# A change to a kernel

A Trainium2 kernel in Tile for eight cores. Each change is traced through the code before it is run; then its result is given, and at the end why.

## The inputs

From the reference program:

~~~python
D_MODEL = 1024
BATCH = 1
SEQ = 1024
DEPTH = 1
GRID_W = 64
CTX_LEN = 256
EPS = 1e-6
GLA_HEADS = 4
GLA_DK = 64
GLA_DV = 128
GLA_QK = GLA_HEADS * GLA_DK
GLA_V = GLA_HEADS * GLA_DV
GLA_RANK = 16
GLA_TAU = 16.0
GLA_CHUNK = 64
FNET_GROUPS = 4
FNET_GD = 64
FNET_W = FNET_GROUPS * FNET_GD
RG_HEADS = 4
RG_HD = 64
RG_W = RG_HEADS * RG_HD
RG_C = 8.0
CONV_W = 4
CONV_LEFT = 1
MIX_W = GLA_V + FNET_W + RG_W
D_FF = -(-8 * D_MODEL // (3 * 256)) * 256
OFF_K = GLA_QK
OFF_V = OFF_K + GLA_QK
OFF_DEC = OFF_V + GLA_V
OFF_OG = OFF_DEC + 2 * GLA_RANK
OFF_F = OFF_OG + GLA_V
OFF_RX = OFF_F + FNET_W
OFF_RG = OFF_RX + RG_W
N_IN = OFF_RG + RG_W
IN_SPLITS = (OFF_K, OFF_V, OFF_DEC, OFF_OG, OFF_F, OFF_RX, OFF_RG)
kernel_name = 'hybrid_gla_fnet_rglru_prefix_dit'
_drawn_inputs = setup_float32
def setup_float32(seed: int = 0) -> dict:
    key = jax.random.key(0)
    ks = jax.random.split(key, 26)
    D = D_MODEL
    def nrm(k, shape, s):
        return jax.random.normal(k, shape, jnp.float32) * s
    u = jax.random.uniform(ks[19], (DEPTH, 2, RG_W), jnp.float32, 0.9, 0.999)
    p = u ** (1.0 / RG_C)
    rg_lam = jnp.log(p) - jnp.log1p(-p)
    return {
        'x': nrm(ks[0], (BATCH, SEQ, D), 1.0),
        'c': nrm(ks[1], (BATCH, D), 1.0),
        'ctx': nrm(ks[2], (BATCH, CTX_LEN, D), 1.0),
        'c_ctx': nrm(ks[3], (D,), 1.0),
        'w_ada': nrm(ks[4], (DEPTH, D, 6 * D), D ** -0.5),
        'b_ada': nrm(ks[5], (DEPTH, 6 * D), 0.01),
        'g_pre_mix': 1.0 + nrm(ks[6], (DEPTH, D), 0.05),
        'g_post_mix': 1.0 + nrm(ks[7], (DEPTH, D), 0.05),
        'g_pre_ffn': 1.0 + nrm(ks[8], (DEPTH, D), 0.05),
        'g_post_ffn': 1.0 + nrm(ks[9], (DEPTH, D), 0.05),
        'w_in': nrm(ks[10], (DEPTH, D, N_IN), D ** -0.5),
        'w_dec': nrm(ks[11], (DEPTH, 2, GLA_RANK, GLA_QK), GLA_RANK ** -0.5),
        'b_dec': nrm(ks[12], (DEPTH, 2, GLA_QK), 0.1),
        'g_gla': 1.0 + nrm(ks[13], (DEPTH, GLA_DV), 0.05),
        'w_conv': nrm(ks[14], (DEPTH, CONV_W, RG_W), CONV_W ** -0.5),
        'b_conv': nrm(ks[15], (DEPTH, RG_W), 0.01),
        'w_rg_a': nrm(ks[16], (DEPTH, 2, RG_HEADS, RG_HD, RG_HD), RG_HD ** -0.5),
        'b_rg_a': nrm(ks[17], (DEPTH, 2, RG_W), 0.01),
        'w_rg_x': nrm(ks[18], (DEPTH, 2, RG_HEADS, RG_HD, RG_HD), RG_HD ** -0.5),
        'b_rg_x': nrm(ks[20], (DEPTH, 2, RG_W), 0.01),
        'rg_lam': rg_lam,
        'w_out': nrm(ks[21], (DEPTH, MIX_W, D), MIX_W ** -0.5),
        'w_ffn_gate': nrm(ks[22], (DEPTH, D, D_FF), D ** -0.5),
        'w_ffn_up': nrm(ks[23], (DEPTH, D, D_FF), D ** -0.5),
        'w_ffn_down': nrm(ks[24], (DEPTH, D_FF, D), D_FF ** -0.5),
    }
def setup_float32(seed=0):
    import zlib
    import numpy as np
    out = dict(_drawn_inputs(seed))
    spreads = {}
    factors = {'ctx': 2.971,
     'b_ada': 2.997,
     'b_dec': 6.745,
     'g_gla': 8.0,
     'b_conv': 5.612,
     'b_rg_a': 64.0,
     'b_rg_x': 64.0}
    for name, (base, spread) in spreads.items():
        noise = np.random.default_rng([zlib.crc32(name.encode()), seed]).standard_normal(out[name].shape)
        drawn = base * np.exp(spread * noise) if base else spread * noise
        out[name] = jnp.asarray(drawn.astype(out[name].dtype))
    for name, factor in factors.items():
        out[name] = (out[name] * factor).astype(out[name].dtype)
    return out
def setup_inputs():
    return {k: jnp.asarray(v).astype(jnp.bfloat16) for k, v in setup_float32(0).items()}
~~~

## The kernel

This version passes the check below.

~~~python
import numpy as np
import ml_dtypes
from concourse import mybir
import concourse.bass as bass
from concourse.libnrt import PhysicalAddress, get_dma_mask_from_physical, logical_to_physical_core_id
DBG = None
BF = mybir.dt.bfloat16
F32 = mybir.dt.float32
U8 = mybir.dt.uint8
AF = mybir.ActivationFunctionType
OP = mybir.AluOpType
AB = ("core_a", "core_b")
GRP = [list(range(8))]
EPS = 1e-6
C_PM, C_ID, C_UI, C_UO, C_WI, C_WO, C_ON, C_CS, C_I2, C_SEL, C_N = 0, 128, 256, 386, 516, 644, 772, 900, 1028, 1156, 1162
def input_shard_spec():
    return {
        "x": (None, "hbm", None),
        "w_dec": (None, None, None, AB),
        "b_dec": (None, None, AB),
        "w_conv": (None, None, AB),
        "b_conv": (None, AB),
        "w_rg_a": (None, None, AB, None, None),
        "w_rg_x": (None, None, AB, None, None),
        "b_rg_a": (None, None, AB),
        "b_rg_x": (None, None, AB),
        "rg_lam": (None, None, AB),
    }
def const_tables():
    c = np.zeros((2, 128, C_N), np.float64)
    t = np.arange(128)[:, None]
    i = np.arange(128)[None, :]
    for half in range(2):
        a = c[half]
        eye = np.eye(128)
        a[:, C_PM:C_PM + 128] = eye[::-1] if half else eye
        a[:, C_ID:C_ID + 128] = eye
        lo, hi = (t <= 63) * 1.0, (t >= 64) * 1.0
        a[:, C_UI:C_UI + 128] = -((t <= i) * 1.0 - lo) / 16
        a[:, C_UI + 128:C_UI + 129] = -lo / 16
        a[:, C_UI + 129] = -1 / 16
        a[:, C_UO:C_UO + 128] = -((t >= i) * 1.0 - hi) / 16
        a[:, C_UO + 128:C_UO + 129] = -hi / 16
        a[:, C_UO + 129] = -1 / 16
        a[:, C_WI:C_WI + 128] = -1.0 * (t > i) / 16
        a[:, C_WO:C_WO + 128] = -1.0 * (t < i) / 16
        a[:, C_ON:C_ON + 128] = 1 / 128.0
        k = np.arange(64)
        ang = 2 * np.pi * np.outer(k, k) / 64
        a[64:, C_CS:C_CS + 64] = np.cos(ang) / 8
        a[64:, C_CS + 64:C_CS + 128] = np.sin(ang) / 8
        a[:64, C_I2:C_I2 + 64] = np.eye(64)
        a[:64, C_I2 + 64:C_I2 + 128] = np.eye(64)
        for o in range(5):
            j = o - 1 if half == 0 else 3 - o
            if 0 <= j < 4:
                a[j, C_SEL + o] = 1
        a[4, C_SEL + 5] = 1
    m = np.zeros((128, 256), np.uint8)
    m[:, :128] = t <= i
    m[:, 128:] = t >= i
    d = np.zeros((8, 128, 16, 128))
    p = np.arange(128)[:, None]
    for r in range(8):
        half, h = r & 1, r >> 1
        tok = 128 * (7 - h if half else h) + np.arange(128)[None, :]
        for hf in range(2):
            for tt in range(4):
                s = 128 * tt + p
                s = 1023 - s if hf else s
                ang = 2 * np.pi * ((s * tok) % 1024) / 1024
                d[r, :, hf * 8 + tt * 2] = np.cos(ang) / 32
                d[r, :, hf * 8 + tt * 2 + 1] = -np.sin(ang) / 32
    bf = ml_dtypes.bfloat16
    return c.astype(bf), m, d.reshape(8, 128, 2048).astype(bf)
class Mem:
    def __init__(self, pool, size):
        self.pool, self.size, self.live = pool, size, []
    def __call__(self, name, shape, dtype, s0, s1, at=None):
        n = int(np.prod(shape[1:])) * {BF: 2, F32: 4, U8: 1}[dtype]
        n = (n + 63) // 64 * 64
        off = 0
        for o, m, a, b in sorted(self.live):
            if a <= s1 and s0 <= b and off < o + m and o < off + n:
                off = o + m
        if at is not None:
            off = at
        assert off + n <= self.size, (name, off, n)
        self.live.append((off, n, s0, s1))
        return self.pool.tile(shape, dtype, name=name, tag=name, offset=off)
def kernel(tc, ins, outs):
    nc = tc.nc
    out = outs[0]
    V, S, G, PE, SP = nc.vector, nc.scalar, nc.gpsimd, nc.tensor, nc.sync
    def act(o, i, f, scale=1.0, bias=0.0, **kw):
        S.activation(o, i, f, bias=bias, scale=scale, **kw)
    def dbg(name, ap):
        if DBG is not None:
            DBG(nc, name, ap)
    with tc.sbuf_pool(name="sb", bufs=1) as pool, tc.psum_pool(name="pp", bufs=8) as pp:
        T = Mem(pool, 192 * 1024 - 2048)
        def ps(shape, dtype=F32, name="ps"):
            return pp.tile(shape, dtype, name=name, tag="ps")
        def nosync(a, b):
            tc.add_manual_dep(a.ins, b.ins.name, mybir.DependencyInfo(mybir.DependencyClass.NoSync, mybir.DependencyReason.DATA), reason="order")
        def sync(a, b):
            tc.add_manual_dep(a.ins, b.ins.name, mybir.DependencyInfo(mybir.DependencyClass.Sync, mybir.DependencyReason.DATA), reason="paced")
        rows = T("rows", [26, 128], BF, 0, 1)
        rows2 = T("rows2", [29, 128], BF, 0, 2)
        SP.dma_start(out=rows[0:8, :], in_=ins["c"][0, :].rearrange("(a p) -> a p", p=128))
        SP.dma_start(out=rows[8:16, :], in_=ins["c_ctx"][:].rearrange("(a p) -> a p", p=128))
        psp = SP.partition_id()
        pac = S.partition_id()
        S.preload_act_table_set("natural_log_exp_and_others")
        pgp = G.partition_id()
        pdv = V.partition_id()
        cnp, mnp, dnp = const_tables()
        cdr = nc.inline_tensor(cnp, name="ctab")
        mdr = nc.inline_tensor(mnp, name="mtab")
        ddr = nc.inline_tensor(dnp, name="dtab")
        wgu = [[T(f"w{j}{b}", [128, 8, 256], BF, 0, 7) for b in range(7)] for j in "gu"]
        wo = [T(f"wo{k}", [128, 1024], BF, 0, 6) for k in range(6)]
        wor = [T(f"wor{k}", [64, 1024], BF, 0, 6) for k in range(4)]
        ct = T("ct", [128, C_N], BF, 0, 9)
        mt = T("mt", [128, 256], U8, 0, 4)
        dt_ = T("dt", [128, 16, 128], BF, 0, 6)
        cst = T("cst", [128, 4], F32, 0, 9)
        ones1 = T("ones1", [1, 128], BF, 0, 9)
        wa1 = T("wa1", [128, 8, 256], BF, 0, 1)
        xt = [T(f"xt{t}", [128, 1024], BF, 0, 1) for t in range(6)]
        wi = T("wi", [128, 8, 736], BF, 0, 3)
        hsp = psp % 2
        hsq = psp // 2
        S.dma_start(out=ct[:], in_=cdr[bass.ds(pac % 2, 1), :, :].rearrange("a p f -> p (a f)"))
        S.dma_start(out=rows[16:18, :], in_=ins["b_ada"][0, bass.ds(pac * 256, 256)].rearrange("(a p) -> a p", p=128))
        S.dma_start(out=rows[18:26, :], in_=ins["g_pre_mix"][0, :].rearrange("(a p) -> a p", p=128))
        S.dma_start(out=mt[:], in_=mdr[:, :])
        def load_x(t):
            SP.dma_start(out=xt[2 + t][:], in_=ins["x"][0, bass.ds((hsp * (3 - 2 * t) + t) * 128, 128), :])
        def load_c(t):
            load_slow(xt[t][:], ins["ctx"][0, bass.ds((hsp * (1 - 2 * t) + t) * 128, 128), :])
        paced = []
        def load_slow(o, i, depth=3):
            d = SP.dma_start(out=o, in_=i)
            if len(paced) >= depth:
                sync(d, paced[-depth])
            paced.append(d)
        def load_w(o, n, base, st):
            src = ins["w_in"][0, :, base:base + n] if st == 0 else ins["w_in"][0, :, bass.ds(hsq * st + base, n)]
            load_slow(wi[:, :, o:o + n], src.rearrange("(k p) f -> p k f", p=128))
        load_x(0)
        load_x(1)
        SP.dma_start(out=wa1[:], in_=ins["w_ada"][0, :, bass.ds(psp * 256, 256)].rearrange("(k p) f -> p k f", p=128))
        load_x(2)
        load_x(3)
        load_c(0)
        load_c(1)
        load_w(512, 64, 1824, 64)
        load_w(576, 32, 1024, 0)
        load_w(608, 64, 2080, 64)
        load_w(672, 64, 1568, 64)
        load_w(192, 64, 256, 64)
        load_w(256, 128, 512, 128)
        load_w(0, 64, 0, 64)
        load_w(384, 128, 1056, 128)
        SP.dma_start(out=rows2[0:8, :], in_=ins["g_pre_ffn"][0, :].rearrange("(a p) -> a p", p=128))
        SP.dma_start(out=rows2[8:9, :], in_=ins["g_gla"][:, :])
        SP.dma_start(out=rows2[9:13, :], in_=ins["b_ada"][0, bass.ds(psp * 512 + 2048, 512)].rearrange("(a p) -> a p", p=128))
        SP.dma_start(out=rows2[13:21, :], in_=ins["g_post_mix"][0, :].rearrange("(a p) -> a p", p=128))
        SP.dma_start(out=rows2[21:29, :], in_=ins["g_post_ffn"][0, :].rearrange("(a p) -> a p", p=128))
        dn = T("dn", [97, 2, 64], BF, 0, 1)
        dw = T("dw", [97, 2, 64], BF, 0, 3)
        rgn = T("rgn", [64, 2, 2, 64], BF, 0, 1)
        rgw = T("rgw", [64, 2, 2, 64], BF, 0, 3)
        bn = T("bn", [1, 3, 2, 64], BF, 0, 1)
        bw = T("bw", [1, 3, 2, 64], BF, 0, 2)
        wcn = T("wcn", [5, 64], BF, 0, 1)
        G.memset(dn[64:97, :, :], 0.0)
        G.memset(cst[:, 0:1], 1.0)
        G.memset(cst[:, 1:2], EPS)
        G.memset(cst[:, 2:3], 1.0 + 2.0 ** -22)
        G.memset(cst[:, 3:4], float(np.log(0.5)))
        G.memset(ones1[:], 1.0)
        one_c, eps_c, tiny_c, lnh_c = cst[:, 0:1], cst[:, 1:2], cst[:, 2:3], cst[:, 3:4]
        G.dma_start(out=wcn[0:4, :], in_=ins["w_conv"][0, :, :])
        G.dma_start(out=wcn[4:5, :], in_=ins["b_conv"][:, :])
        G.dma_start(out=dn[64:80, 0, :], in_=ins["w_dec"][0, 0, :, :])
        G.dma_start(out=dn[80:96, 1, :], in_=ins["w_dec"][0, 1, :, :])
        G.dma_start(out=dn[96:97, :, :], in_=ins["b_dec"][:, :, :])
        G.dma_start(out=rgn[:, 0, :, :], in_=ins["w_rg_a"][0, :, 0, :, :].rearrange("d i o -> i d o"))
        G.dma_start(out=rgn[:, 1, :, :], in_=ins["w_rg_x"][0, :, 0, :, :].rearrange("d i o -> i d o"))
        lr = T("lr", [97, 768], BF, 0, 4)
        G.memset(lr[96:97, :], 1.0)
        G.dma_start(out=bn[:, 0, :, :], in_=ins["b_rg_a"][:, :, :])
        G.dma_start(out=bn[:, 1, :, :], in_=ins["b_rg_x"][:, :, :])
        G.dma_start(out=bn[:, 2, :, :], in_=ins["rg_lam"][:, :, :])
        wa2 = T("wa2", [128, 8, 512], BF, 0, 2)
        for q in range(2):
            load_slow(wa2[:, 4 * q:4 * q + 4, :],
                      ins["w_ada"][0, 512 * q:512 * q + 512, bass.ds(psp * 512 + 2048, 512)].rearrange("(k p) f -> p k f", p=128))
        for q in range(2):
            load_slow(dt_[:, 8 * q:8 * q + 8, :].rearrange("p a b -> p (a b)"),
                      ddr[bass.ds(psp, 1), :, 1024 * q:1024 * q + 1024].rearrange("a p f -> p (a f)"))
        xo = T("xo", [128, 1024], BF, 0, 6)
        osp = (hsq * (hsp * 2 + 1) + hsp * 3) % 4
        load_slow(xo[:], ins["x"][0, bass.ds(osp * 128, 128), :])
        for k in (4, 5, 0, 1, 2, 3):
            load_slow(wo[k][:], ins["w_out"][0, 128 * k:128 * k + 128, :])
        for k in range(4):
            load_slow(wor[k][:], ins["w_out"][0, 768 + 64 * k:832 + 64 * k, :])
        def load_ffn(b):
            for j, n in enumerate(("w_ffn_gate", "w_ffn_up")):
                for q in range(2):
                    load_slow(wgu[j][b][:, 4 * q:4 * q + 4, :],
                              ins[n][0, 512 * q:512 * q + 512, 256 * b:256 * b + 256].rearrange("(k p) f -> p k f", p=128))
        for b in range(7):
            load_ffn(b)
        pm, idn = ct[:, C_PM:C_PM + 128], ct[:, C_ID:C_ID + 128]
        def bcast(o, i, pat, kind):
            with tc.collective(replica_groups=GRP, shared_outs=[o], sems=1) as cc:
                (r,) = cc.sems
                inc = cc.remote_dma_broadcast_einops(o, i, remote_sem=r, **{kind: pat})
                cc.wait_inc(r, inc, acquire=[o])
        ET = mybir.EngineType
        with tc.manual_schedule(engines={ET.PE, ET.Activation, ET.DVE, ET.Pool}):
            rx = T("rx", [64, 8, 68], BF, 0, 3)
            rxc = T("rxc", [64, 260], BF, 0, 3)
            am = T("am", [128, 2, 4, 128], BF, 2, 4)
            G.memset(rx[:], 0.0)
            G.memset(rxc[:], 0.0)
            pr = ps([128, 26], BF)
            PE.transpose(pr[:], rows[:], idn[0:26, 0:26])
            ptp = ps([128, 6])
            for d in range(2):
                PE.matmul(ptp[64 * d:64 * d + 64, :], wcn[:], ct[0:5, C_SEL:C_SEL + 6], start=True, stop=True, skip_group_check=True)
            prm1 = T("prm1", [128, 26], F32, 0, 2)
            V.tensor_copy(prm1[:], pr[:])
            sgm = T("sgm", [128, 16], F32, 0, 1)
            scb = T("scb", [128, 2, 8], BF, 0, 3)
            V.tensor_scalar(sgm[:], prm1[:, 0:16], -1.0, 40.0, OP.mult, OP.min)
            act(sgm[:], sgm[:], AF.Exp)
            V.tensor_scalar(sgm[:], sgm[:], 1.0, None, OP.add)
            V.reciprocal(sgm[:], sgm[:])
            V.tensor_tensor(scb[:].rearrange("p a b -> p (a b)"), sgm[:], prm1[:, 0:16], OP.mult)
            tp = T("tp", [128, 6], F32, 0, 3)
            V.tensor_copy(tp[:], ptp[:])
            pm1 = ps([128, 2, 2])
            for b in range(2):
                for k in range(8):
                    PE.matmul(pm1[:, b, :], wa1[:, k, b * 128:b * 128 + 128], scb[:, :, k], start=(k == 0), stop=(k == 7),
                              skip_group_check=True)
            hT = T("hT", [128, 8, 768], BF, 1, 3)
            junk = T("junk", [128, 1024], BF, 1, 1)
            junk2 = T("junk2", [128, 1024], BF, 1, 1)
            mm1 = T("mm1", [128, 2, 2], F32, 0, 1)
            ev1 = T("ev1", [128, 8, 4], F32, 0, 2)
            dg = T("dg", [64, 5, 128], BF, 1, 3)
            sst = {t0: T(f"ss{t0}", [128, 4], F32, 1, 1) for t0 in (2, 4, 0)}
            def squares(t0):
                act(junk[:], xt[t0][:], AF.Square, accum_out=sst[t0][:, 0:1])
                V.scalar_tensor_tensor(junk2[:], xt[t0 + 1][:], 1.0, xt[t0 + 1][:], OP.mult, OP.mult, accum_out=sst[t0][:, 1:2])
            def scales(t0):
                ss = sst[t0]
                act(ss[:, 2:4], ss[:, 0:2], AF.Ln, scale=1.0 / 1024, bias=eps_c)
                act(ss[:, 2:4], ss[:, 2:4], AF.Exp, scale=-0.5)
                for t in (t0, t0 + 1):
                    V.tensor_scalar(xt[t][:], xt[t][:], ss[:, 2 + t - t0:3 + t - t0], None, OP.mult)
            squares(2)
            for b in range(2):
                V.tensor_scalar(mm1[:, b, :], pm1[:, b, :], prm1[:, 16 + b:17 + b], None, OP.add)
            bcast(ev1[:], mm1[:].rearrange("p a b -> p (a b)"), "R p f -> S p R f", "repeat")
            scales(2)
            for o in range(5):
                act(dg[:, o, :], ct[0:64, C_I2:C_I2 + 128], AF.Copy, scale=tp[0:64, o:o + 1])
            squares(4)
            scales(4)
            squares(0)
            scales(0)
            mod1 = ev1[:].rearrange("p r (b c) -> p (r b) c", c=2)
            g1 = T("g1", [128, 8, 2], F32, 1, 2)
            V.tensor_scalar(g1[:], mod1[:, 8:16, :], 1.0, None, OP.add)
            V.tensor_tensor(g1[:], g1[:], prm1[:, 18:26].unsqueeze(2).to_broadcast([128, 8, 2]), OP.mult)
            hdv = pdv % 2
            hgp = pgp % 2
            for d in range(2):
                sel = bass.ds(hgp, 1) if d == 0 else bass.ds(1 - hgp, 1)
                G.tensor_scalar(dw[64:97, d:d + 1, :], dn[64:97, sel, :], -1.0, None, OP.mult)
                G.tensor_copy(rgw[:, :, d:d + 1, :], rgn[:, :, sel, :])
                G.tensor_copy(bw[:, :, d:d + 1, :], bn[:, :, sel, :])
            ym = T("ym", [128, 4, 2, 256], BF, 2, 5)
            sc = T("sc", [128, 4, 128], BF, 2, 4)
            G.memset(am[:], 0.0)
            G.memset(ym[64:128, :, :, 128:256], 0.0)
            G.memset(sc[64:128, 3, :], 0.0)
            G.tensor_copy(wi[:, :, 64:128], wi[:, :, 0:64])
            G.tensor_copy(wi[:, :, 128:192], wi[:, :, 192:256])
            def evac(k, px, lo, c):
                if (k + c) % 2:
                    act(hT[:, k, lo[0]:lo[1]], px, AF.Identity, scale=g1[:, k, c:c + 1], bias=mod1[:, k, c:c + 1])
                else:
                    V.tensor_scalar(hT[:, k, lo[0]:lo[1]], px, g1[:, k, c:c + 1], mod1[:, k, c:c + 1], OP.mult, OP.add)
            for k2 in range(4):
                px = ps([128, 2, 512], BF)
                for q in range(2):
                    for t in range(4):
                        PE.transpose(px[:, q, t * 128:t * 128 + 128], xt[2 + t][:, (2 * k2 + q) * 128:(2 * k2 + q) * 128 + 128], pm)
                for q in range(2):
                    evac(2 * k2 + q, px[:, q, :], (256, 768), 0)
            for k4 in range(2):
                px = ps([128, 4, 256], BF)
                for q in range(4):
                    for t in range(2):
                        PE.transpose(px[:, q, t * 128:t * 128 + 128], xt[t][:, (4 * k4 + q) * 128:(4 * k4 + q) * 128 + 128], pm)
                for q in range(4):
                    evac(4 * k4 + q, px[:, q, :], (0, 256), 1)
            dbg("hT", hT[:])
            def proj(o, m, lo, n):
                p = ps([128, n])
                for k in range(8):
                    PE.matmul(p[0:m, :], wi[:, k, o:o + m], hT[:, k, lo:lo + n], start=(k == 0), stop=(k == 7))
                return p
            def proj_kv(t2):
                p = ps([128, 2, 192])
                for w in range(2):
                    t = 2 * t2 + w
                    for k in range(8):
                        PE.matmul(p[:, w, :], hT[:, k, t * 128:t * 128 + 128], wi[:, k, 192:384], start=(k == 0), stop=(k == 7),
                                  skip_group_check=True)
                return p
            kv = T("kv", [128, 6, 192], BF, 2, 4)
            rgf = T("rgf", [128, 512], BF, 2, 4)
            po = proj(512, 96, 256, 512)
            act(rx[:, :, 2:66], po[0:64, :].rearrange("p (a b) -> p a b", b=64), AF.Copy)
            V.tensor_copy(lr[64:96, 256:768], po[64:96, :])
            pc = proj(512, 96, 0, 256)
            act(rxc[:, 2:258], pc[0:64, :], AF.Copy)
            V.tensor_copy(lr[64:96, 0:256], pc[64:96, :])
            pb = ps([128, 3])
            for j in range(3):
                PE.matmul(pb[:, j:j + 1], bw[:, j, :, :].rearrange("p a b -> p (a b)"), ones1[:, 0:1], start=True, stop=True,
                          skip_group_check=True)
            rc = T("rc", [128, 3], F32, 1, 3)
            pp2 = proj(608, 128, 256, 512)
            pl = ps([128, 4, 128])
            plc = ps([128, 2, 64])
            for t in (2, 3, 4, 5, 0, 1):
                o = plc[:, t, :] if t < 2 else pl[:, t - 2, :]
                w = dw[64:97, 0, :] if t < 2 else dw[64:97, :, :].rearrange("p a b -> p (a b)")
                PE.matmul(o, lr[64:97, t * 128:t * 128 + 128], w, start=True, stop=True, skip_group_check=True)
            y0 = T("y0", [128, 640], F32, 3, 3)
            sp = T("sp", [128, 640], BF, 3, 3)
            plf, plcf = pl[:].rearrange("p a b -> p (a b)"), plc[:].rearrange("p a b -> p (a b)")
            V.tensor_scalar(y0[:, 128:640], plf, 40.0, None, OP.min)
            V.tensor_scalar(y0[:, 0:128], plcf, 40.0, None, OP.min)
            act(y0[:], y0[:], AF.Exp)
            pu, puc = ps([128, 512]), ps([128, 256])
            for o in range(5):
                PE.matmul(pu[:], dg[:, o, :], rx[0:64, :, o:o + 64], start=(o == 0), stop=(o == 4))
            for o in range(5):
                PE.matmul(puc[:], dg[:, o, :], rxc[:, o:o + 256], start=(o == 0), stop=(o == 4))
            V.tensor_copy(rgf[:], pp2[:])
            V.tensor_copy(rc[:], pb[:])
            kk = T("kk", [128, 4], F32, 1, 3)
            V.tensor_scalar(kk[:, 2:3], rc[:, 2:3], -1.0, None, OP.mult)
            V.tensor_scalar(kk[:, 0:1], kk[:, 2:3], 40.0, None, OP.min)
            V.tensor_scalar(rc[:, 0:2], rc[:, 0:2], 0.5, None, OP.mult)
            act(y0[:], y0[:], AF.Ln, bias=one_c)
            u = T("u", [128, 768], BF, 2, 3)
            act(u[:, 256:768], pu[:], AF.Identity, bias=tp[:, 5:6])
            V.tensor_scalar(u[:, 0:256], puc[:], tp[:, 5:6], None, OP.add)
            act(kk[:, 0:1], kk[:, 0:1], AF.Exp)
            act(kk[:, 0:1], kk[:, 0:1], AF.Ln, bias=one_c)
            V.tensor_tensor(sp[:, 128:640], y0[:, 128:640], plf, OP.max)
            V.tensor_tensor(sp[:, 0:128], y0[:, 0:128], plcf, OP.max)
            V.tensor_tensor(kk[:, 0:1], kk[:, 0:1], kk[:, 2:3], OP.max)
            V.tensor_scalar(kk[:, 1:2], kk[:, 0:1], -8.0, None, OP.mult)
            V.tensor_scalar(kk[:, 2:3], kk[:, 0:1], -4.0, None, OP.mult)
            spc = sp[:, 0:128].rearrange("p (a b) -> p a b", b=64)
            spo = sp[:, 128:640].rearrange("p (a d b) -> p a d b", d=2, b=64)
            pf = ps([128, 4, 128])
            for t in range(4):
                PE.matmul(pf[:, t, :], rgf[64:128, t * 128:t * 128 + 128], ct[64:128, C_CS:C_CS + 128], start=True, stop=True,
                          skip_group_check=True)
            fc = T("fc", [128, 512], BF, 3, 4)
            V.tensor_copy(fc[:], pf[:].rearrange("p a b -> p (a b)"))
            evf = T("evf", [128, 8, 512], BF, 3, 5)
            bcast(evf[:], fc[:], "R p f -> S p R f", "repeat")
            S.preload_act_table_set("exp_and_others")
            th = T("th", [128, 2, 768], F32, 2, 3)
            aa = T("aa", [128, 768], F32, 2, 3.5)
            a2 = T("a2", [128, 768], F32, 2, 3)
            bx = T("bx", [128, 768], F32, 2, 3.5)
            hi = T("hi", [64, 768], F32, 2, 4)
            ho = T("ho", [64, 512], F32, 3, 4)
            ap = T("ap", [64, 512], F32, 3, 4)
            msg = T("msg", [64, 129], F32, 3, 4)
            for j in range(2):
                for lo, n in ((256, 512), (0, 256)):
                    p = ps([128, n])
                    PE.matmul(p[:], rgw[:, j, :, :].rearrange("p a b -> p (a b)"), u[0:64, lo:lo + n], start=True, stop=True)
                    act(th[:, j, lo:lo + n], p[:], AF.Tanh, scale=0.5, bias=rc[:, j:j + 1])
            p23 = proj_kv(1)
            pw = ps([128, 4, 2, 64])
            pwc = ps([128, 2, 64])
            PE.matmul(pw[:, :, 0, :], ct[:, C_WI:C_WI + 128], spo[:, :, 0, :], start=True, stop=True, skip_group_check=True)
            PE.matmul(pw[:, :, 1, :], ct[:, C_WO:C_WO + 128], spo[:, :, 1, :], start=True, stop=True, skip_group_check=True)
            PE.matmul(pwc[:], ct[:, C_WI:C_WI + 128], spc, start=True, stop=True)
            pex = ps([128, 6, 2])
            for t in range(2):
                PE.matmul(pex[0:64, t, :], spc[:, t, :], ct[:, C_UI + 128:C_UI + 130], start=True, stop=True, skip_group_check=True)
            for d, c0 in ((0, C_UI), (1, C_UO)):
                for t in range(4):
                    PE.matmul(pex[64 * d:64 * d + 64, 2 + t, :], spo[:, t, d, :], ct[:, c0 + 128:c0 + 130], start=True, stop=True,
                              skip_group_check=True)
            V.tensor_copy(kv[:, 2:4, :], p23[:])
            act(a2[:], th[:, 0, :], AF.Exp, scale=kk[:, 1:2], bias=kk[:, 1:2])
            act(aa[:], th[:, 0, :], AF.Exp, scale=kk[:, 2:3], bias=kk[:, 2:3])
            V.scalar_tensor_tensor(th[:, 1, 0:256], th[:, 1, 0:256], 1.0, u[:, 0:256], OP.add, OP.mult)
            V.scalar_tensor_tensor(th[:, 1, 256:768], th[:, 1, 256:768], 1.0, u[:, 256:768], OP.add, OP.mult)
            p45 = proj_kv(2)
            V.tensor_copy(kv[:, 4:6, :], p45[:])
            p01 = proj_kv(0)
            V.tensor_copy(kv[:, 0:2, :], p01[:])
            e3 = T("e3", [128, 4, 2, 64], BF, 3, 3)
            e3c = T("e3c", [128, 2, 64], BF, 3, 3)
            e1 = T("e1", [128, 512], BF, 3, 3)
            e2 = T("e2", [128, 512], BF, 3, 3)
            ex = T("ex", [128, 6, 2], F32, 3, 4)
            S.preload_act_table_set("natural_log_exp_and_others")
            act(a2[:], a2[:], AF.Ln, scale=-1.0, bias=tiny_c)
            act(e3[:], pw[:], AF.Exp)
            act(e3c[:], pwc[:], AF.Exp)
            act(ex[0:64, 0:2, :], pex[0:64, 0:2, :], AF.Exp)
            act(ex[:, 2:6, :], pex[:, 2:6, :], AF.Exp)
            act(a2[:], a2[:], AF.Exp, scale=0.5, bias=lnh_c)
            ke = T("ke", [128, 4, 2, 64], BF, 3, 3)
            kec = T("kec", [128, 2, 64], BF, 3, 3)
            V.tensor_tensor(kec[:], e3c[:], kv[:, 0:2, 0:64], OP.mult)
            V.tensor_tensor(ke[:], e3[:], kv[:, 2:6, 0:64].unsqueeze(2).to_broadcast([128, 4, 2, 64]), OP.mult)
            pbc = ps([128, 4, 128])
            for d, c0 in ((0, C_UI), (1, C_UO)):
                for t in range(4):
                    PE.matmul(pbc[64 * d:64 * d + 64, t, :], spo[:, t, d, :], ct[:, c0:c0 + 128], start=True, stop=True,
                              skip_group_check=True)
            pq = ps([128, 512])
            for k in range(8):
                PE.matmul(pq[:], wi[:, k, 0:128], hT[:, k, 256:768], start=(k == 0), stop=(k == 7))
            pkv = ps([128, 4, 128])
            pkc = ps([128, 2, 128])
            for t in range(2):
                PE.matmul(pkc[0:64, t, :], kec[:, t, :], kv[:, t, 64:192], start=True, stop=True, skip_group_check=True)
            for t in range(4):
                PE.matmul(pkv[:, t, :], ke[:, t, :, :].rearrange("p a b -> p (a b)"), kv[:, 2 + t, 64:192], start=True, stop=True,
                          skip_group_check=True)
            V.tensor_tensor(bx[:, 0:256], a2[:, 0:256], th[:, 1, 0:256], OP.mult)
            V.tensor_tensor_scan(hi[:, 0:256], aa[0:64, 0:256], bx[0:64, 0:256], 0.0, OP.mult, OP.add)
            V.tensor_tensor(bx[:, 256:768], a2[:, 256:768], th[:, 1, 256:768], OP.mult)
            V.tensor_tensor_scan(hi[:, 256:768], aa[0:64, 256:768], bx[0:64, 256:768], hi[:, 255:256], OP.mult, OP.add)
            V.tensor_copy(msg[:, 128:129], hi[:, 767:768])
            st = T("st", [128, 6, 128], F32, 3, 3.5)
            V.tensor_copy(st[0:64, 0, :], pkc[0:64, 0, :])
            V.scalar_tensor_tensor(st[0:64, 1, :], st[0:64, 0, :], ex[0:64, 1, 1:2], pkc[0:64, 1, :], OP.mult, OP.add)
            for t in range(4):
                o = st[0:64, 2 + t, :] if t < 3 else msg[:, 0:128]
                V.scalar_tensor_tensor(o, st[0:64, 1 + t, :], ex[0:64, 2 + t, 1:2], pkv[0:64, t, :], OP.mult, OP.add)
            evs = T("evs", [64, 8, 129], F32, 3.6, 4)
            bcast(evs[:], msg[:], "R p f -> S p R f", "repeat")
            act(e1[:], pbc[:].rearrange("p a b -> p (a b)"), AF.Exp)
            act(e2[:], pbc[:].rearrange("p a b -> p (a b)"), AF.Exp, scale=-1.0)
            for t in range(4):
                act(sc[0:64, t, :], st[0:64, 1 + t, :], AF.Copy, scale=ex[0:64, 2 + t, 0:1])
            pk = ps([128, 512])
            for k in range(8):
                PE.matmul(pk[:], wi[:, k, 128:256], hT[:, k, 256:768], start=(k == 0), stop=(k == 7))
            pr2 = ps([128, 29], BF)
            PE.transpose(pr2[:], rows2[:], idn[0:29, 0:29])
            pm2 = ps([128, 4])
            for b in range(4):
                for k in range(8):
                    PE.matmul(pm2[:, b:b + 1], wa2[:, k, b * 128:b * 128 + 128], scb[:, 0, k:k + 1], start=(k == 0), stop=(k == 7),
                              skip_group_check=True)
            prm = T("prm", [128, 29], F32, 2, 9)
            V.tensor_copy(prm[:], pr2[:])
            mm2 = T("mm2", [128, 4], F32, 2, 5)
            V.tensor_tensor(mm2[:], pm2[:], prm[:, 9:13], OP.add)
            ev2 = T("ev2", [128, 8, 4], F32, 2, 7)
            bcast(ev2[:], mm2[:], "R p f -> S p R f", "repeat")
            qt = T("qt", [128, 512], BF, 3, 4)
            kt = T("kt", [128, 512], BF, 3, 4)
            V.scalar_tensor_tensor(qt[:], pq[:], 0.125, e1[:], OP.mult, OP.mult)
            V.tensor_tensor(kt[:], pk[:], e2[:], OP.mult)
            pg = proj(384, 128, 256, 512)
            for d in range(2):
                pa = ps([128, 4, 128])
                for t in range(4):
                    PE.matmul(pa[:, t, :], kt[64 * d:64 * d + 64, t * 128:t * 128 + 128], qt[64 * d:64 * d + 64, t * 128:t * 128 + 128],
                              start=True, stop=True, skip_group_check=True)
                V.copy_predicated(am[:, d, :, :], mt[:, d * 128:d * 128 + 128].unsqueeze(1).to_broadcast([128, 4, 128]), pa[:])
            og = T("og", [128, 512], F32, 3, 4)
            lg = T("lg", [128, 512], F32, 3, 3.5)
            V.tensor_scalar(lg[:], pg[:], -1.0, 40.0, OP.mult, OP.min)
            V.tensor_scalar(og[:], pg[:], prm[:, 8:9], None, OP.mult)
            act(lg[:], lg[:], AF.Exp)
            act(lg[:], lg[:], AF.Ln, bias=one_c)
            act(lg[:], lg[:], AF.Exp, scale=-1.0)
            so = T("so", [128, 4, 128], F32, 3, 3.5)
            cd = T("cd", [128, 4], F32, 3, 4)
            V.tensor_copy(so[64:128, 2, :], pkv[64:128, 3, :])
            for t in (1, 0):
                V.scalar_tensor_tensor(so[64:128, t, :], so[64:128, t + 1, :], ex[64:128, 3 + t, 1:2], pkv[64:128, t + 1, :], OP.mult, OP.add)
            for t in (2, 1, 0):
                act(sc[64:128, t, :], so[64:128, t, :], AF.Copy, scale=ex[64:128, 2 + t, 0:1])
            qd = T("qd", [64, 512], BF, 3, 4)
            V.tensor_copy(cd[64:128, 3:4], ex[64:128, 5, 0:1])
            V.tensor_copy(cd[64:128, 2:3], ex[64:128, 5, 1:2])
            V.tensor_tensor(cd[64:128, 1:2], cd[64:128, 2:3], ex[64:128, 4, 1:2], OP.mult)
            V.tensor_tensor(cd[64:128, 0:1], cd[64:128, 1:2], ex[64:128, 3, 1:2], OP.mult)
            for t in range(3):
                V.tensor_tensor(cd[64:128, t:t + 1], cd[64:128, t:t + 1], ex[64:128, 2 + t, 0:1], OP.mult)
            for t in range(4):
                V.tensor_scalar(qd[:, t * 128:t * 128 + 128], qt[64:128, t * 128:t * 128 + 128], cd[64:128, t:t + 1], None, OP.mult)
            pot = ps([128, 4, 128])
            for t in range(4):
                PE.matmul(pot[:, t, :], kv[:, 2 + t, 64:192], am[:, 0, t, :], start=(t == 0), stop=False, skip_group_check=True)
                PE.matmul(pot[:, t, :], kv[:, 2 + t, 64:192], am[:, 1, t, :], start=False, stop=False, skip_group_check=True)
                PE.matmul(pot[:, t, :], sc[:, t, :], qt[:, t * 128:t * 128 + 128], start=False, stop=False, skip_group_check=True)
            V.tensor_tensor_scan(ho[:, ::-1], aa[64:128, 767:255:-1], bx[64:128, 767:255:-1], 0.0, OP.mult, OP.add)
            V.tensor_tensor_scan(ap[:, ::-1], aa[64:128, 767:255:-1], aa[64:128, 767:255:-1], 1.0, OP.mult, OP.bypass)
            V.tensor_tensor(ho[:], ho[:], hi[:, 256:768], OP.add)
            yF = T("yF", [128, 2, 128], BF, 3.6, 6)
            evf5 = evf[:].rearrange("p (b h c) (t f) -> p b h c t f", b=2, h=2, t=4)
            for b in range(2):
                py = ps([128, 128])
                for hh in range(2):
                    n = 0
                    for hf in range(2):
                        for tt in range(4):
                            for cs in range(2):
                                PE.matmul(py[64 * hh:64 * hh + 64, :], evf5[:, b, hh, hf, tt, cs * 64:cs * 64 + 64],
                                          dt_[:, hf * 8 + tt * 2 + cs, :], start=(n == 0), stop=(n == 15), skip_group_check=True)
                                n += 1
                V.tensor_copy(yF[:, b, :], py[:])
            ge = T("ge", [64, 512], F32, 3, 4)
            rg = rgf[0:64, :]
            G.tensor_tensor(ge[:], rg, rg, OP.mult)
            G.tensor_scalar(ge[:], ge[:], 0.044715, 1.0, OP.mult, OP.add)
            G.tensor_tensor(ge[:], ge[:], rg, OP.mult)
            G.tensor_scalar(ge[:], ge[:], -1.5957691216057308, 40.0, OP.mult, OP.min)
            act(ge[:], ge[:], AF.Exp)
            act(ge[:], ge[:], AF.Ln, bias=one_c[0:64, :])
            act(ge[:], ge[:], AF.Exp, scale=-1.0)
            G.tensor_tensor(og[:], og[:], lg[:], OP.mult)
            G.tensor_tensor(ge[:], ge[:], rg, OP.mult)
            rs = T("rs", [64, 1, 129], F32, 4, 4)
            rb = T("rb", [64, 128], BF, 4, 4)
            pick = bass.ds((pdv // 2) * 2 + 1 - hdv, 1)
            V.tensor_copy(rb[:].unsqueeze(1), evs[:, pick, 0:128])
            V.tensor_copy(rs[:, :, 128:129], evs[:, pick, 128:129])
            potf = pot[:].rearrange("p a b -> p (a b)")
            PE.matmul(potf, rb[:], qd[:], start=False, stop=True, skip_group_check=True)
            sq = T("sq", [128, 512], BF, 4, 4)
            act(sq[:], potf, AF.Square)
            V.scalar_tensor_tensor(ho[:], ap[:], rs[:, 0, 128:129], ho[:], OP.mult, OP.add)
            yg = T("yg", [128, 512], BF, 4, 4)
            V.tensor_tensor(yg[:], potf, og[:], OP.mult)
            pss = ps([128, 512])
            PE.matmul(pss[:], ct[:, C_ON:C_ON + 128], sq[:], start=True, stop=True)
            ln = T("ln", [128, 512], F32, 4, 4)
            rn = T("rn", [128, 512], BF, 4, 4)
            act(ln[:], pss[:], AF.Ln, bias=eps_c)
            act(rn[:], ln[:], AF.Exp, scale=-0.5)
            for c in range(2):
                V.tensor_tensor(ym[0:64, :, c, 128:256] if c == 0 else ym[0:64, :, c, 255:127:-1],
                                ho[:].rearrange("p (a b) -> p a b", b=128), ge[:].rearrange("p (a b) -> p a b", b=128), OP.mult)
            for c in range(2):
                V.tensor_tensor(ym[:, :, c, 0:128] if c == 0 else ym[:, :, c, 127::-1], yg[:].rearrange("p (a b) -> p a b", b=128),
                                rn[:].rearrange("p (a b) -> p a b", b=128), OP.mult)
            dbg("ym", ym[:, :, 0, :])
            evy = T("evy", [128, 8, 256], BF, 4, 5)
            bcast(evy[:], ym[:].rearrange("p a c f -> p (a c) f"), "R p S f -> S p R f", "rearrange")
            gp = T("gp", [128, 2, 1024], BF, 3.6, 9)
            gd = T("gd", [128, 2, 8, 128], BF, 3.6, 4)
            gc = T("gc", [128, 2, 8], F32, 3.6, 4)
            e2v = ev2[:].rearrange("p r b -> p (r b)")
            m2 = T("m2", [128, 8], F32, 3.6, 7)
            for j in range(2):
                V.tensor_tensor(gc[:, j, :], e2v[:, 24 * j:24 * j + 8], prm[:, 13 + 8 * j:21 + 8 * j], OP.mult)
            V.scalar_tensor_tensor(m2[:], e2v[:, 16:24], 1.0, prm[:, 0:8], OP.add, OP.mult)
            for j in range(2):
                V.tensor_tensor(gd[:, j, :, :], idn.unsqueeze(1).to_broadcast([128, 8, 128]),
                                gc[:, j, :].unsqueeze(2).to_broadcast([128, 8, 128]), OP.mult)
                for n in range(2):
                    p = ps([128, 512])
                    PE.matmul(p[:], ct[:, C_ON:C_ON + 128], gd[:, j, 4 * n:4 * n + 4, :], start=True, stop=True)
                    act(gp[:, j, n * 512:n * 512 + 512], p[:], AF.Copy, scale=128.0)
            yT = T("yT", [128, 4, 256], BF, 5, 6)
            V.tensor_copy(yT[:].unsqueeze(2), evy[:].rearrange("p (h c) f -> p h c f", c=2)[:, :, bass.ds(hdv, 1), :])
        for b in range(7, 11):
            for j in range(2):
                wgu[j].append(T(f"w{'gu'[j]}{b}", [128, 8, 256], BF, 4.6, 7))
            load_ffn(b)
        pz = [ps([128, 512]) for _ in range(2)]
        blocks = [(yF[:, 0, :], wo[4]), (yF[:, 1, :], wo[5])] + [(yT[:, h, 0:128], wo[h]) for h in range(4)]
        blocks += [(yT[0:64, h, 128:256], wor[h]) for h in range(4)]
        for i, (l, w) in enumerate(blocks):
            for n in range(2):
                PE.matmul(pz[n][:], l, w[:, n * 512:n * 512 + 512], start=(i == 0), stop=(i == len(blocks) - 1))
        def sumsq(a, b, tag, s):
            jn = T("jn" + tag, [128, 2, 512], BF, s, s)
            ss = T("sq" + tag, [128, 4], F32, s, s)
            act(jn[:, 0, :], a, AF.Square, accum_out=ss[:, 0:1])
            act(jn[:, 1, :], b, AF.Square, accum_out=ss[:, 1:2])
            V.tensor_tensor(ss[:, 2:3], ss[:, 0:1], ss[:, 1:2], OP.add)
            act(ss[:, 3:4], ss[:, 2:3], AF.Ln, scale=1.0 / 1024, bias=eps_c)
            last = S.activation(ss[:, 3:4], ss[:, 3:4], AF.Exp, scale=-0.5)
            return ss[:, 3:4], last
        r1, _ = sumsq(pz[0][:], pz[1][:], "a", 6)
        tz = T("tz", [128, 1024], F32, 6, 6)
        x1 = T("x1", [128, 1024], F32, 6, 9)
        for n in range(2):
            c = slice(n * 512, n * 512 + 512)
            V.tensor_tensor(tz[:, c], pz[n][:], gp[:, 0, c], OP.mult)
        for n in range(2):
            c = slice(n * 512, n * 512 + 512)
            V.scalar_tensor_tensor(x1[:, c], tz[:, c], r1, xo[:, c], OP.mult, OP.add)
        dbg("x1", x1[:])
        r2, last = sumsq(x1[:, 0:512], x1[:, 512:1024], "b", 6)
        nosync(S.preload_act_table_set("silu_and_others"), last)
        xb = T("xb", [128, 1024], BF, 6, 7)
        hf2 = T("hf2", [128, 8, 128], BF, 6, 7)
        for q in range(2):
            V.tensor_scalar(xb[:, 512 * q:512 * q + 512], x1[:, 512 * q:512 * q + 512], r2, None, OP.mult)
            pt = ps([128, 4, 128], BF)
            for k in range(4):
                PE.transpose(pt[:, k, :], xb[:, (4 * q + k) * 128:(4 * q + k) * 128 + 128], idn)
            for k in range(4):
                kk_ = 4 * q + k
                if k % 2:
                    act(hf2[:, kk_, :], pt[:, k, :], AF.Identity, scale=m2[:, kk_:kk_ + 1], bias=e2v[:, 8 + kk_:9 + kk_])
                else:
                    V.tensor_scalar(hf2[:, kk_, :], pt[:, k, :], m2[:, kk_:kk_ + 1], e2v[:, 8 + kk_:9 + kk_], OP.mult, OP.add)
        dbg("hf2", hf2[:])
        wd = [T(f"wd{k}", [128, 1024], BF, 6, 8) for k in range(22)]
        for k in range(22):
            load_slow(wd[k][:], ins["w_ffn_down"][0, 128 * k:128 * k + 128, :])
        at = T("at", [128, 22, 128], BF, 7, 8)
        sl = [T(f"sl{i}", [128, 2, 128], F32, 7, 7) for i in range(3)]
        for b in range(11):
            pgu = ps([128, 2, 2, 128])
            for s in range(2):
                for j in range(2):
                    for k in range(8):
                        PE.matmul(pgu[:, j, s, :], wgu[j][b][:, k, s * 128:s * 128 + 128], hf2[:, k, :], start=(k == 0), stop=(k == 7),
                                  skip_group_check=True)
            last = S.activation(sl[b % 3][:], pgu[:, 0, :, :], AF.Silu)
            V.tensor_tensor(at[:, 2 * b:2 * b + 2, :], sl[b % 3][:], pgu[:, 1, :, :], OP.mult)
        pd = [ps([128, 512]) for _ in range(2)]
        for n in range(2):
            for k in range(22):
                PE.matmul(pd[n][:], at[:, k, :], wd[k][:, n * 512:n * 512 + 512], start=(k == 0), stop=(k == 21))
        nosync(S.preload_act_table_set("natural_log_exp_and_others"), last)
        r3, _ = sumsq(pd[0][:], pd[1][:], "c", 9)
        zt = T("zt", [128, 1024], F32, 9, 9)
        for n in range(2):
            c = slice(n * 512, n * 512 + 512)
            V.tensor_tensor(zt[:, c], pd[n][:], gp[:, 1, c], OP.mult)
        NP = 4
        W = 1024 // NP
        ob = [T(f"ob{n}", [128, W], BF, 9, 9) for n in range(NP)]
        gat = [T(f"gat{n}", [128, 8, W], BF, 9, 9) for n in range(NP)]
        for n in range(NP):
            c = slice(n * W, n * W + W)
            V.scalar_tensor_tensor(ob[n][:], zt[:, c], r3, x1[:, c], OP.mult, OP.add)
        with tc.collective(replica_groups=GRP, shared_outs=[g[:] for g in gat], sems=NP) as cc:
            for arm in tc.SwitchCoreId([mybir.EngineType.Pool], n=512):
                rank = arm.logical % 8
                base = arm.logical - rank
                me = arm.pa.phys
                if rank != 0:
                    dst = logical_to_physical_core_id(base, arm.node_id_4, trn_type="TRN2")
                    pa = PhysicalAddress.from_phys(dst, node_id=arm.node_id_4)
                    mask = get_dma_mask_from_physical(me, dst)
                    slot = 7 - rank // 2 if rank % 2 else rank // 2
                    for n in range(NP):
                        cc.remote_dma(gat[n][:, slot, :], ob[n][:], remote_sem=cc.sems[n], pid=pa.pnc, routing_id=pa.rid,
                                      dma_engine_mask=mask)
                else:
                    cc.wait_entry_barrier(synchronizes=[g[:] for g in gat])
                    tot = 0
                    for k in range(1, 8):
                        src = logical_to_physical_core_id(base + k, arm.node_id_4, trn_type="TRN2")
                        tot += bin(get_dma_mask_from_physical(src, me)).count("1")
                    for n in range(NP):
                        cc.wait_inc(cc.sems[n], tot, acquire=[gat[n][:]])
        with tc.If(psp == 0):
            for n in range(NP):
                c = slice(n * W, n * W + W)
                SP.dma_start(out=out[0, 0:128, c], in_=ob[n][:])
                SP.dma_start(out=out[0, 128:1024, c].rearrange("(t p) f -> p t f", p=128), in_=gat[n][:, 1:8, :])
~~~

## The check

Each version is built for the chip and then run in the instruction-level simulator with its race detector on. The run must end, and the outputs must be finite and agree with the reference within bounds. A version can fail by a data race, a semaphore race, a deadlock, NaN or inf, wrong values, a read of memory that it has not written, or a refusal by the build. The simulator fills memory that was never written with NaN and refuses most reads of bytes that still belong to an earlier tile. Tile gives a tile its slot at its first write; tiles of one tag take their slots in the order in which the code first writes them, while other ready work may be reordered; a deadlock over slots is found when the kernel is built. The race detector takes semaphore waits and drains, with what follows from them, as order. Queue order serves between TensorE's matmuls and transposes, except in the row-tile case below; on another engine it does not order a compute instruction's write after an earlier compute instruction's read, whatever the distance. It also counts as data races, when nothing orders them, two engines on one PSUM bank and 32-partition quadrant, reads included; two matmuls from different row tiles of one tiling mode into one bank and quadrant; and two Pool instructions in which different Q7 cores both read or both write the same 16 partitions, the cores being counted from each operand's start partition. A wait on an engine's compute instruction covers its earlier compute instructions. Most reads of SBUF or PSUM bytes last written under another tensor's name are refused, padding included.

## Change 1, to the kernel above

~~~diff
--- before.py
+++ after.py
@@ -287,6 +287,23 @@
                 G.tensor_scalar(dw[64:97, d:d + 1, :], dn[64:97, sel, :], -1.0, None, OP.mult)
                 G.tensor_copy(rgw[:, :, d:d + 1, :], rgn[:, :, sel, :])
                 G.tensor_copy(bw[:, :, d:d + 1, :], bn[:, :, sel, :])
+            zz = T("zz", [128, 512], F32, 0, 4)
+            zb = T("zb", [128, 512], F32, 0, 4)
+            zc = T("zc", [128, 512], BF, 0, 4)
+            V.memset(zz[:], 2.0)
+            V.memset(zb[:], 3.0)
+            V.tensor_scalar(zz[:], zz[:], 1.0, 2.0, OP.add, OP.mult)
+            V.reciprocal(zz[:], zz[:])
+            V.tensor_tensor(zc[:], zc[:], zc[:], OP.mult)
+            V.tensor_tensor(zb[:], zb[:], zb[:], OP.mult)
+            V.tensor_scalar(zb[:], zb[:], 0.0, None, OP.max)
+            G.tensor_copy(zb[:], zz[:])
+            G.tensor_tensor(zb[:], zb[:], zz[:], OP.mult)
+            G.tensor_scalar(zb[:], zz[:], 1.0, 2.0, OP.mult, OP.add)
+            G.tensor_scalar(zc[:], zc[:], 1.0, 2.0, OP.mult, OP.add)
+            act(zb[:], zz[:], AF.Exp)
+            act(zc[:], zz[:], AF.Exp)
+            act(zc[:], zc[:], AF.Exp)
             ym = T("ym", [128, 4, 2, 256], BF, 2, 5)
             sc = T("sc", [128, 4, 128], BF, 2, 4)
             G.memset(am[:], 0.0)
~~~

### Trace

1. The diff has one hunk, inside the manual-schedule block, between the `for d in range(2)` Pool copies and the allocation of `ym`.
 - `zz`, `zb`: [128, 512] F32, 2048 bytes per partition each, lifetime 0 to 4; `zc`: [128, 512] BF, 1024 bytes, lifetime 0 to 4.
 - Seven VectorE instructions: two memsets, `tensor_scalar` and `reciprocal` on `zz`, `tensor_tensor` on `zc`, `tensor_tensor` and `tensor_scalar` on `zb`.
 - Four Pool instructions on `zb` and `zc`, reading `zz`, `zb`, `zc`.
 - Three ScalarE `Exp` instructions: into `zb`, into `zc`, and `zc` onto itself.
 - No PSUM bank, collective, hand-made semaphore or pool tag of an existing tile is named. The offsets of later tiles may move.

2. Space comes first, since `assert off + n <= self.size` runs while the kernel is traced. The limit is 192*1024 - 2048 = 194560 bytes. The early tiles stack as follows: `rows` and `rows2` end at 512; the fourteen first gate/up tiles at 57856; `wo` at 70144; `wor` at 78336; `ct` (2324 rounded to 2368) at 80704; `mt` at 80960; `dt` at 85056; `cst` and `ones1` at 85376; `wa1` at 89472; `xt` at 101760; `wi` at 113536; `dn` to `wcn` at 116736; `lr` at 118272; `wa2` at 126464; `xo` at 128512; `rx` and `rxc` at 130176. `am` starts at stage 2 and goes into the dead `wa1` space at 85376.
 Then `prm1`, `sgm`, `scb`, `tp` end at 130496, `hT` at 142784, `junk` and `junk2` at 146880, `mm1` and `ev1` at 147072, `dg` at 148352, the three `ss` tiles at 148544, `g1` at 148608. Hence `zz` is 148608 to 150656, `zb` to 152704, `zc` to 153728.

3. Does a later tile overflow? `ym`, `sc`, `kv`, `rgf`, `y0`, `sp`, `u` fit into the dead `wa1`/`xt` space up to 101248. `fc` and `msg` take the `bn`/`bw` space, `evf` takes exactly `wa2`'s 8192 bytes, `aa` and `e3` take `junk`'s. Above 153728 come `rc` and `kk` (153856), `th` (160000), `a2` (163072), `bx` (166144), `hi` (169216), `ho` (171264), `ap` (173312), `e1` and `e2` (175360), `ke` (176384), `st` (179456), `qt` and `kt` (181504), `og` (183552), `lg` (185600), `so` (187648), `qd` (188672), `ge` (190720). The top of these tiles is 190720, which is 3840 bytes below the limit. From 3.6 on, `wi`, `hT` and other dead space serves `evs`, `gp`, `gd`, `evy`. The tiles of 4.6 and later do not overlap the lifetime 0 to 4 and see the same long-lived neighbours as before. Space closes.

4. Operand legality. All new operands are SBUF tiles starting at partition 0 with a free size of 512, and the offsets are multiples of 64. The Trainium skill's SBUF page asks for a start at a multiple of the element size, which holds. Pool touches no PSUM. Two-input VectorE instructions use one tile twice, so both inputs start in the same quadrant. `Exp` is already used by this kernel with the same float `bias` default in `act`. Nothing here is refused.

5. Who writes `zz` before it is read? `V.memset(zz[:], 2.0)` comes first; then (2+1)*2 = 6 and its reciprocal 1/6. Every later `zz` read, by Pool and by ScalarE, has that writer. `zz` closes.

6. Who writes `zb`? `V.memset(zb[:], 3.0)` precedes `V.tensor_tensor(zb[:], zb[:], zb[:], OP.mult)`, giving 9; the max with 0 leaves 9. Pool then overwrites it with 1/6, multiplies it by `zz`, and overwrites it with 1/6*1+2. ScalarE writes exp(1/6). Finite and written before each read.

7. Who writes `zc`? The lines that name it are, in order: `zc = T("zc", [128, 512], BF, 0, 4)`, then `V.tensor_tensor(zc[:], zc[:], zc[:], OP.mult)`. Only `zz` and `zb` have a memset. The multiplication therefore has `zc` as both inputs and as output, and no earlier instruction writes `zc`. The next lines, `G.tensor_scalar(zc[:], zc[:], 1.0, 2.0, OP.mult, OP.add)` and `act(zc[:], zz[:], AF.Exp)`, come later. Could another order put `act(zc[:], zz[:], AF.Exp)` ahead? It writes what the two earlier instructions read and write, so its dependencies hold it behind them, and VectorE and Pool issue as written in this block.

8. Could bytes of another tile stand in for the missing write? The range 152704 to 153728 lies above every tile placed before it; step 2 ends at 148608. Nothing in the kernel wrote those bytes under any name by then, and an older name would be refused as well. The read is of memory never written, filled with NaN by the simulator. It has no condition and happens on all 128 partitions on every core.

9. Would the NaN be met in an output instead? `zc` is read only by its own chain; `act(zc[:], zz[:], AF.Exp)` overwrites the whole tile with exp(1/6), and no line outside the hunk names `zc`. So outputs would not carry it; what is met is the read itself, at the multiplication.

10. Races on the way. VectorE writes `zz` and `zb`, Pool reads and writes them, ScalarE follows; these are ordinary tile accesses, for which Tile emits the semaphore waits. The hunk's Pool instructions all start at partition 0 and span 128, so each Q7 core works its own 16 partitions in them, and Tile's waits order their accesses to one tile too. No race.

11. Deadlock. VectorE's new instructions wait on nothing of Pool's or ScalarE's in the hunk; Pool waits on VectorE; ScalarE waits on both. Later VectorE work, such as `evac`, waits on TensorE only. The waits run one way, so no cycle forms.

12. Weighing up: space fits, operands are legal, order is acyclic, and the real outputs use none of the three tiles. One fault is certain on every schedule: `zc` is multiplied by itself before any instruction has written it. The forecast is a refused read of unwritten memory at that VectorE instruction, with a NaN found on the way as the lesser alternative.

Verdict before the run: it reads memory that it has not written, or goes out of bounds (chance of passing: 3 in 100).

### Result

The version read memory that it had not written, or went out of bounds.

~~~text
concourse.bass_interp.WorkerFailure: Worker process crashed during simulation: 1 (exit code 1), 2 (exit code 1), 3 (exit code 1), 4 (exit code 1), 5 (exit code 1), 6 (exit code 1), 7 (exit code 1), 8 (exit code 1)
Worker 1 raised RuntimeError: Attempt to read data for sbuf tensor zc_334 (id: 74) accessed memory that's uninitialized
(The other workers' errors are in this exception's `raised`, and on stderr.)
~~~

## Trying a fix

Steps 7 and 8 of the trace found this fault: the uninitialized read of "sbuf tensor zc_334" is `V.tensor_tensor(zc[:], zc[:], zc[:], OP.mult)`, with memsets only for `zz` and `zb`. A repair supplies a whole-tile write of `zc` ahead of that multiplication.

~~~diff
--- before.py
+++ after.py
@@ -293,4 +293,5 @@
             V.memset(zz[:], 2.0)
             V.memset(zb[:], 3.0)
+            V.memset(zc[:], 1.0)
             V.tensor_scalar(zz[:], zz[:], 1.0, 2.0, OP.add, OP.mult)
             V.reciprocal(zz[:], zz[:])
~~~

The memset covers all 128 partitions and 512 columns of `zc`, so the product is 1, Pool makes it 3 and ScalarE replaces it with finite exponentials. No tile is added, so the tiles summed in step 3 still end at 190720 of 194560 bytes. One VectorE instruction joins a chain whose waits run one way. What remains is a fault that the early stop hid, for example among the shifted offsets of later tiles; none is evident, so a pass is likely. Chance of passing: 94 in 100.

The patched version passed the check.

The run confirms that a full write of `zc` ahead of the multiplication removes the refused read and that no other fault stood behind it; the patched version was not run on a chip. The patch cures the fault and gives up nothing of the change, adding one VectorE instruction and no wait on another engine's work in the hunk. The fill could also stand anywhere later before the multiplication.

## Why change 1 failed

The deciding rule is the check's: a VectorE instruction's read of memory that the version has not written is refused, whether or not the value reaches an output. Before the change no tile of that name existed, so no line could read it.

By the code, a chip would compute on leftover bytes, yet `act(zc[:], zz[:], AF.Exp)` overwrites every element from `zz`, and no line outside the added ones reads `zc`. The outputs would not change, so only the checker objects. Not run on a chip.

The trace in hindsight. The forecast was right. Step 7 decided it, by finding no writer of `zc` before the multiplication. Its list of the lines that name `zc` leaves out the last, `act(zc[:], zc[:], AF.Exp)`, which comes after the multiplication and does not change the finding.

Step 3's sums recount to 190720. It is inexact about `msg`, which takes 576 bytes from 116096, runs past `bw` and ends 64 bytes inside `wcn`'s dead space.

Step 8 is inexact in "step 2 ends at 148608": that is the end of the tiles before `zz`, and `zb` ends at 152704, where `zc` begins. Its conclusion stands.

Step 10 is inexact in "Pool reads and writes them": Pool writes `zb` and `zc` and only reads `zz`.

Step 11 is false in "Later VectorE work, such as `evac`, waits on TensorE only": for example `V.tensor_tensor(sp[:, 128:640], y0[:, 128:640], plf, OP.max)` waits on ScalarE's `Ln` into `y0`. No cycle follows, since the added instructions wait only on earlier ones.

The patched version's pass settles space, operands, races and deadlock for these additions.

To carry over. When a change adds scratch tiles and in-place arithmetic on them, find for each instruction that reads one of them an earlier write, under that tile's own name, of all the bytes that it reads; a fill of its sibling tiles is not one.
